# A change to a kernel

A Trainium2 kernel in Tile. Each change is traced through the code before it is run; then its result is given, and at the end why.

## The inputs

From the reference program:

~~~python
D_MODEL = 1024
BATCH = 1
SEQ = 256
DEPTH = 1
SSM_GROUP = 16
SSM_STATE = 64
SSM_WIDTH = D_MODEL // 2
SSM_GROUPS = SSM_WIDTH // SSM_GROUP
HEAD_DIM = 64
N_HEADS = D_MODEL // HEAD_DIM
N_KV = N_HEADS // 4
HPG = N_HEADS // N_KV
ATTN_WIDTH = N_HEADS * HEAD_DIM
KV_WIDTH = N_KV * HEAD_DIM
CMP_BLOCK = 32
CMP_STRIDE = 16
CMP_HIDDEN = 4 * HEAD_DIM
SLC_BLOCK = 64
SLC_TOPK = 16
WINDOW = 512
Q_CHUNK = 64
FORCED_SCORE = 1e4
IN_WIDTH = ATTN_WIDTH + 6 * KV_WIDTH + 3 * N_HEADS + SSM_WIDTH + 2 * D_MODEL
N_GROUPS = 4
EXP_PER_GROUP = 8
N_EXPERTS = N_GROUPS * EXP_PER_GROUP
TOPK_IN_GROUP = 2
D_EXPERT = D_MODEL // 4
MOE_BLOCK = 128
EPS = 1e-6
NEG = -1e30
GRID_W = 64
CTX_LEN = 256
NA_HEADS = 8
NA_WIN_R = 8
NA_WIN_C = 16
GQA_HEADS = 8
GQA_KV_HEADS = 2
Q_BLOCK = 128
ROPE_THETA = 10000.0
N_EXPERTS_2 = 32
TOP_K = 4
D_FF = D_MODEL
SWIGLU_LIMIT = 7.0
SWIGLU_ALPHA = 1.702
EXPERT_BLOCK = 128
NORM_EPS = 1e-6
NA_WIDTH = NA_HEADS * HEAD_DIM
IN_COLS = sum(IN_SPLITS)
def setup_inputs(seed=0):
    out = dict(first_inputs(seed))
    for name, value in second_inputs(seed + 1).items():
        if name != "x":
            out[name + "_2"] = value
    return out
def setup_inputs(seed=0):
    import zlib
    import numpy as np
    out = dict(_drawn_inputs(seed))
    spreads = {}
    factors = {'ada_b': 2.86,
     'norm1_g': 8.0,
     'ssm_lam_re': 8.0,
     'ssm_lam_im': 3.211,
     'ssm_log_dt': 3.302,
     'ssm_b_re': 4.525,
     'ssm_b_im': 6.224,
     'ssm_c_re': 5.281,
     'ssm_c_im': 4.282,
     'nsa_cmp_pos': 8.0,
     'norm2_g': 2.701,
     'moe_b_group': 8.0,
     'moe_b_expert': 7.041,
     'g_pre_mix_2': 2.766,
     'g_post_ffn_2': 4.008,
     'rpb_2': 4.691,
     'g_qnorm_2': 4.212,
     'g_knorm_2': 6.384,
     'b_router_2': 3.074,
     'b_gu_2': 8.0,
     'b_dn_2': 8.0}
    for name, (base, spread) in spreads.items():
        noise = np.random.default_rng([zlib.crc32(name.encode()), seed]).standard_normal(out[name].shape)
        drawn = base * np.exp(spread * noise) if base else spread * noise
        out[name] = __import__('jax').numpy.asarray(drawn.astype(out[name].dtype))
    for name, factor in factors.items():
        out[name] = (out[name] * factor).astype(out[name].dtype)
    return out
~~~

## The kernel

This version passes the check below. Parts that the changes do not touch are left out, as marked.

~~~python
import math
from collections import deque
from contextlib import ExitStack
import numpy as np
import concourse.bass as bass
import concourse.bacc as bacc
import concourse.tile as tile
from concourse import mybir
from concourse.bass import ds
from concourse.bass_utils import run_bass_kernel_spmd
F32 = mybir.dt.float32
I32 = mybir.dt.int32
U32 = mybir.dt.uint32
AF = mybir.ActivationFunctionType
ALU = mybir.AluOpType
AX = mybir.AxisListType
PSUM = bass.MemoryType.PSUM
P = 128
D = 1024
T = 256
NEG = -1e30
NR1 = 3
NR2 = 3
MAGIC = 1.5 * 2.0 ** 23
def shape_constants():
# ... lines 26 to 31 left out
    parts["iota"] = np.tile(np.arange(T), (P, 1))
# ... lines 33 to 54 left out
def bcast(ap, shape):
    return ap.to_broadcast(shape)
def backwards(ap):
    dims = [list(x) for x in ap.ap]
    step, n = dims[-1]
    return bass.AP(tensor=ap.tensor, offset=ap.offset + step * (n - 1), ap=dims[:-1] + [[-step, n]])
class Ring:
    def __init__(self, eng, pieces):
        self.eng = eng
        self.pieces = pieces
        self.index = {key: i for i, (key, _) in enumerate(pieces)}
        self.tiles = {}
        self.free = deque()
        self.limit = {}
        self.loaded = 0
        self.used = 0
    def add(self, pool, n, until=None):
        self.limit[id(pool)] = len(self.pieces) if until is None else self.index[until]
        self.free.extend([pool] * n)
        self._load()
    def _load(self):
        while self.loaded < len(self.pieces):
            self.free = deque(x for x in self.free if self.limit[id(x)] > self.loaded)
            if not self.free:
                break
            pool = self.free.popleft()
            key, loads = self.pieces[self.loaded]
            w = pool.tile([P, 4096], F32, tag="w", name=f"w{self.loaded}")
            for dst, src in loads(w):
                self.eng.dma_start(dst, src)
            self.tiles[key] = (w, pool)
            self.loaded += 1
    def get(self, key):
        return self.tiles[key][0]
    def done(self, n=1):
        for _ in range(n):
            self.free.append(self.tiles[self.pieces[self.used][0]][1])
            self.used += 1
        self._load()
def body(tc, a, off, stop=None, dump=None):
    nc = tc.nc
    with ExitStack() as es:
        _body(tc, nc, a, off, es, stop, dump)
def _body(tc, nc, a, off, es, stop, dump):
    V, S, G, PE = nc.vector, nc.scalar, nc.gpsimd, nc.tensor
    cst = es.enter_context(tc.tile_pool(name="cst", bufs=1, reuse_waits="tile"))
    psum = es.enter_context(tc.tile_pool(name="psum", bufs=1, space=PSUM))
    sm = es.enter_context(tc.tile_pool(name="sm", bufs=4, reuse_waits="tile"))
    def ps(tag, bufs, name=None):
        return psum.tile([P, 512], F32, tag=tag, bufs=bufs, name=name or tag)
    def mmps():
        return ps("mm", 3)
    def trps():
        return ps("tr", 2)
    C = cst.tile([P, sum(v[1] for v in off.values())], F32, name="C")
    def k(key):
        o, n = off[key]
        return C[:, o:o + n]
    def cols(w, c0, n):
        return w.rearrange("(p c) f -> p c f", p=P)[:, :, c0:c0 + n]
    def whole(src_of):
        return src_of
    def piece_cols(w, c0, n):
        return lambda t: [(t[:, :8 * n].rearrange("p (c f) -> p c f", c=8), cols(w, c0, n))]
# ... lines 119 to 122 left out
    def half(tag, v, h):
        pieces.append(((tag, v, h), piece_cols(ada if tag == "ada" else wmod, v * 1024 + h * 512, 512)))
    def win(key, c0, n=512):
        pieces.append((key, piece_cols(w_in, c0, n)))
# ... lines 127 to 149 left out
    def load_nwo(t, j):
        r = t.rearrange("p (g i f) -> p g i f", g=2, i=4)
        return [(r[64 * s:64 * s + 64, gp], nwo[s, :, gp, :, 512 * j:512 * j + 512]) for s in range(2) for gp in range(2)]
# ... lines 153 to 159 left out
    def load_gu1(t, e):
        r = t.rearrange("p (j c f) -> p j c f", j=2, c=8)
        return [(r[:, j], moe1[j][e].rearrange("(p c) f -> p c f", p=P)) for j in range(2)]
    def load_dn1(t, e):
        r = t.rearrange("p (j c f) -> p j c f", j=2, c=2)
        return [(r[:, j], moe1[2][e + j].rearrange("(p c) f -> p c f", p=P)) for j in range(2)]
# ... lines 166 to 197 left out
    ring = Ring(nc.sync, pieces)
    ringp = es.enter_context(tc.tile_pool(name="ring", bufs=5, reuse_waits="tile"))
    x1 = cst.tile([P, 2, D], F32, name="x1")
    sta = es.enter_context(ExitStack())
    pa = sta.enter_context(tc.tile_pool(name="pa", bufs=1, reuse_waits="tile"))
    hcp = es.enter_context(ExitStack())
    phc = hcp.enter_context(tc.tile_pool(name="phc", bufs=1, side="right"))
    hcT = phc.tile([P, 8, T], F32, tag="hc", name="hcT")
    scn = es.enter_context(ExitStack())
    psn = scn.enter_context(tc.tile_pool(name="psn", bufs=1, side="right", reuse_waits="tile"))
    stp = es.enter_context(ExitStack())
    pp = stp.enter_context(tc.tile_pool(name="pp", bufs=1, side="right", reuse_waits="tile"))
    ident = k("ident")
    Q = nc.sync
    def vec_pc(name, src):
        t = cst.tile([P, 8], F32, name="v_" + name)
        Q.dma_start(t, src.rearrange("(p c) -> p c", p=P))
        return t
    lam = pp.tile([16, 2, P], F32, name="lam")
    ldt = pp.tile([16, 2], F32, name="ldt")
    braw = pp.tile([P, 2, 16, 16], F32, name="braw")
    craw = pp.tile([P, 2, 4, 64], F32, name="craw")
    dcol = psn.tile([P, 4], F32, name="dcol")
    cx = pp.tile([P, 2, D], F32, name="cx")
    posr = psn.tile([32, P], F32, name="posr")
    w2 = psn.tile([P, 2, 2, 64], F32, name="w2")
    gkb = cst.tile([P, 64], F32, name="gkb")
    gqb = cst.tile([P, 64], F32, name="gqb")
    ab = cst.tile([P, 6, 8], F32, name="ab")
    bm = cst.tile([P, 6, 8], F32, name="bm_")
# ... lines 228 to 249 left out
    def const_col(v, name):
        t = cst.tile([P, 1], F32, name=name)
        V.memset(t, v)
        return t
# ... lines 254 to 257 left out
    sh3 = cst.tile([P, 8, 2], F32, name="sh3")
    sc3 = cst.tile([P, 8, 2], F32, name="sc3")
    sh4 = cst.tile([P, 8, 1], F32, name="sh4")
    gc = cst.tile([P, 4, 8, 1], F32, name="gc")
    sh2 = cst.tile([P, 8, 1], F32, name="sh2")
    sc2 = cst.tile([P, 8, 1], F32, name="sc2")
    A2 = cst.tile([P, 8], F32, name="A2")
    sc4 = cst.tile([P, 8, 1], F32, name="sc4")
    A4 = cst.tile([P, 8], F32, name="A4")
    iota = k("iota")
    def router_weights(ws, bs, name):
        F = sum(w.shape[1] for w in ws)
        w = cst.tile([P, 8, F], F32, name="rw" + name)
        b = cst.tile([P, F], F32, name="rb" + name)
        o = 0
        for wp, bp in zip(ws, bs):
            f = wp.shape[1]
            Q.dma_start(w[:, :, o:o + f], wp.rearrange("(p c) f -> p c f", p=P))
            Q.dma_start(b[:, o:o + f], bass.AP(tensor=bp.tensor, offset=bp.offset, ap=[[0, P], [1, f]]))
            o += f
        return w, b
    def fold_router(w, b, A, sh):
        F = w.shape[2]
        pt = mmps()
        for c in range(8):
            PE.matmul(pt[:, :F], bcast(sh[:, c], [P, P]), w[:, c, :], start=(c == 0), stop=(c == 7))
        V.tensor_tensor(b, b, pt[:, :F], op=ALU.add)
        G.tensor_tensor(w, w, bcast(A[:, :, None], [P, 8, F]), op=ALU.mult)
# ... lines 286 to 293 left out
    def silu_into(dst, src, n):
        th = sm.tile([P, 8], F32, name="th")
        S.activation(th, src, AF.Tanh, scale=0.5)
        h = sm.tile([P, 8], F32, name="hx")
        V.tensor_scalar(h, src, 0.5, None, op0=ALU.mult)
        V.scalar_tensor_tensor(dst, bcast(th[:, :, None], [P, 8, n]), 1.0, bcast(h[:, :, None], [P, 8, n]),
                               op0=ALU.add, op1=ALU.mult)
    def in_order():
        return tc.manual_schedule(engines={mybir.EngineType.PE, mybir.EngineType.Activation, mybir.EngineType.DVE})
    ordered = es.enter_context(ExitStack())
    ordered.enter_context(in_order())
    cs = cst.tile([P, 8, 32], F32, name="cs")
    silu_into(cs, ctile, 32)
    cs2 = cst.tile([P, 8, 32], F32, name="cs2")
    silu_into(cs2[:, :, 0:16], c2t, 16)
    silu_into(cs2[:, :, 16:32], cct, 16)
    def mod_rows(key, lhs, pool=None):
        w = ring.get(key).rearrange("p (c f) -> p c f", c=8)
        pt = mmps()
        for c in range(8):
            j = c % 4
            PE.matmul(pt[32 * j:32 * j + 32, :], lhs[:, c, :], w[:, c, :], start=(c < 4), stop=(c >= 4), tile_position=(0, 32 * j))
        ring.done()
        rows = (pool or sm).tile([P, 512], F32, tag="modrows", bufs=2 if pool else 1, name="rows")
        S.copy(rows, pt)
        return rows
    def pick(pt, h, rows, sel=None):
        sel = k("ecol") if sel is None else sel
        n = sel.shape[1]
        rv = rows.rearrange("q (p c) -> q c p", c=8)
        for c in range(8):
            PE.matmul(pt[64 * h:64 * h + 64, n * c:n * c + n], rv[:, c, :], sel, start=True, stop=True, tile_position=(0, 64 * h))
    def add_bias(dst, pt, bias):
        n = dst.shape[2]
        V.tensor_tensor(dst, pt[:, :8 * n].rearrange("p (c n) -> p c n", c=8), bcast(bias[:, :, None], [dst.shape[0], 8, n]), op=ALU.add)
    def mod_half(tag, v, h, dst, bias, sel=None):
        r = slice(64 * h, 64 * h + 64)
        pt = trps()
        pick(pt, h, mod_rows((tag, v, h), cs if tag == "ada" else cs2), sel)
        add_bias(dst[r], pt[r], bias[r])
    def mod_pc(tag, v, dst, bias, sel=None):
        for h in range(2):
            mod_half(tag, v, h, dst, bias, sel)
    def expand(cols, dst):
        dv = dst.rearrange("q (p c) -> q c p", c=8)
        for h in range(2):
            pt = mmps()
            for c in range(4):
                PE.matmul(pt[:, P * c:P * c + P], bcast(cols[:, 4 * h + c:4 * h + c + 1], [P, P]), ident, start=True, stop=True)
            S.copy(dv[:, 4 * h:4 * h + 4], pt.rearrange("q (c p) -> q c p", c=4))
    def rstd_of(src, n, name, keep=None):
        pool = keep or sm
        tag = name if keep else ""
        r2 = pool.tile([P, n], F32, tag=f"rt{n}" + tag, name="rt" + name)
        for i in range(n):
            rstd_row(src[:, i], r2[:, i:i + 1], name + str(i))
        return r2
    def rstd_row(src, dst, name):
        ss = sm.tile([P, 2], F32, tag="ss", name="ss" + name)
        for h in range(2):
            S.activation(ps("o", 1), src[:, 512 * h:512 * h + 512], AF.Square, accum_out=ss[:, h:h + 1])
        V.tensor_tensor(ss[:, 0:1], ss[:, 0:1], ss[:, 1:2], op=ALU.add)
        V.tensor_scalar(ss[:, 0:1], ss[:, 0:1], 1.0 / D, 1e-6, op0=ALU.mult, op1=ALU.add)
        G.tensor_tensor(dst, ss[:, 0:1], mhalf, op=ALU.pow)
# ... lines 358 to 371 left out
    ctab = [psn.tile([P, 4, T], F32, tag=f"ct{b}", name=f"ct{b}") for b in range(4)]
    stab = [psn.tile([P, 4, T], F32, tag=f"st{b}", name=f"st{b}") for b in range(4)]
    par = psn.tile([P, 4, 16], F32, name="par")
    BT = psn.tile([P, 4, 2, P], F32, name="BT")
    CT = psn.tile([P, 2, 16, 32], F32, name="CT")
    hT = pa.tile([P, 8, T], F32, name="hT")
    def exact_exp(dst, src, shape, tag):
        def tl(nm, dt=F32):
            return pp.tile(shape, dt, name=f"{tag}_{nm}")
# ... lines 381 to 396 left out
    def sincos(sin_dst, cos_dst, turns, tmp):
        V.tensor_scalar(tmp, turns, MAGIC, -MAGIC, op0=ALU.add, op1=ALU.add)
        V.tensor_tensor(turns, turns, tmp, op=ALU.subtract)
        tp = float(np.float32(2 * math.pi) * np.float32(1 - 2.0 ** -23))
        S.activation(sin_dst, turns, AF.Sin, scale=tp)
        V.scalar_tensor_tensor(tmp, turns, -1.0, turns, op0=ALU.mult, op1=ALU.max)
        S.activation(cos_dst, tmp, AF.Sin, scale=-tp, bias=halfpi[:tmp.shape[0]])
    dt = pp.tile([16, 2], F32, name="dt")
    exact_exp(dt, ldt, [16, 2], "e1")
    prm = pp.tile([16, 4, P], F32, name="prm")
    tmp = pp.tile([16, 8, P], F32, tag="prt", name="prt")
    dtb = bcast(dt[:, :, None], [16, 2, 64])
    def v2(x):
        return x.rearrange("i (s q) -> i s q", s=2)
# ... lines 411 to 437 left out
    def tables(b):
        tn = pp.tile([P, 4, T], F32, tag="tn", bufs=2, name="tn")
        t2 = pp.tile([P, 4, T], F32, tag="t2", bufs=1, name="t2")
        G.tensor_tensor(tn, bcast(k("iota")[:, None, :], [P, 4, T]), bcast(par[:, 1, 4 * b:4 * b + 4, None], [P, 4, T]), op=ALU.mult)
        sincos(stab[b], ctab[b], tn, t2)
    def scan_weights():
        bd = pp.tile([P, 2, 16, 32], F32, tag="prt", name="bd")
        G.memset(bd, 0.0)
        bt = pp.tile([P, 4, 16, 16], F32, tag="t2", bufs=1, name="bt")
        def crb(j):
            return bcast(par[:, 2 + j, :, None], [P, 16, 16])
# ... lines 449 to 469 left out
    sh1 = cst.tile([P, 8, 1], F32, name="sh1")
    sc1 = cst.tile([P, 8, 1], F32, name="sc1")
# ... lines 472 to 488 left out
    A1 = cst.tile([P, 8], F32, name="A1")
# ... lines 490 to 492 left out
    def proj_T(w, c0, pt, o=0, x=None, n=8):
        x = hT if x is None else x
        for c in range(n):
            PE.matmul(pt[:, o:o + T], w[:, c, c0:c0 + 128], x[:, c, :], start=(c == 0), stop=(c == n - 1))
    def proj(w, c0, ncol, pt, n_t, x=None):
        x = hT if x is None else x
        for c in range(8):
            PE.matmul(pt[:, :ncol], x[:, c, 128 * n_t:128 * n_t + 128], w[:, c, c0:c0 + ncol], start=(c == 0), stop=(c == 7))
    def wv(key, c=8):
        w = ring.get(key)
        return w.rearrange("p (c f) -> p c f", c=c)
    tables(0)
    uT = psn.tile([P, 4, T], F32, name="uT")
# ... lines 506 to 521 left out
    pb = sta.enter_context(tc.tile_pool(name="pb", bufs=1, reuse_waits="tile"))
    pw = scn.enter_context(tc.tile_pool(name="pw", bufs=2, side="right", reuse_waits="tile"))
    yT = pa.tile([P, 4, T], F32, name="yT")
    def gelu(dst, src, shape):
        sq = pw.tile([P, 2, T], F32, tag="rot2", bufs=1, name="gsq")[:, 0, :]
        S.activation(sq, src, AF.Square)
        V.tensor_scalar(sq, sq, 0.044715, 1.0, op0=ALU.mult, op1=ALU.add)
        V.tensor_tensor(sq, sq, src, op=ALU.mult)
        S.activation(sq, sq, AF.Tanh, scale=math.sqrt(2.0 / math.pi))
        V.tensor_scalar(sq, sq, 0.5, 0.5, op0=ALU.mult, op1=ALU.add)
        V.tensor_tensor(dst, sq, src, op=ALU.mult)
    def scan_block(b):
        py = ps("o", 1)
        for i4 in range(4):
# ... lines 536 to 543 left out
            t1 = pw.tile([P, 2, T], F32, tag="rot1", bufs=3, name="rot1")
            t2 = pw.tile([P, 2, T], F32, tag="rot2", bufs=1, name="rot2")
# ... lines 546 to 549 left out
            z = pw.tile([P, 2, T], F32, tag="z", name="z")
# ... lines 551 to 553 left out
            s = pw.tile([P, 2, T], F32, tag="rot1", bufs=3, name="s")
# ... lines 555 to 560 left out
        yb = pw.tile([P, T], F32, tag="yb", bufs=1, name="yb")
# ... lines 562 to 578 left out
    def project_q(gp):
        w = wv(("q", gp))
        for i2 in range(2):
            pt = mmps()
            for ii in range(2):
                i = 2 * i2 + ii
                for c in range(8):
                    for s in range(2):
                        PE.matmul(pt[64 * s:64 * s + 64, T * ii:T * ii + T], w[:, c, 256 * s + 64 * i:256 * s + 64 * i + 64], hT[:, c, :],
                                  start=(c == 0), stop=(c == 7), tile_position=(0, 64 * s))
            S.copy(qT[:, 4 * gp + 2 * i2:4 * gp + 2 * i2 + 2, :], pt.rearrange("p (b t) -> p b t", b=2))
        ring.done()
    kz = pb.tile([P, 2, 4, T], F32, name="kz")
    vt = pb.tile([P, 2, 2, T], F32, name="vt")
    kcz = pb.tile([P, 4, 32], F32, name="kcz")
    vcz = pb.tile([P, 4, 4, 64], F32, name="vcz")
    qT = pb.tile([P, 8, T], F32, tag="qT", name="qT")
    gts = pb.tile([P, 2, 48], F32, name="gts")
    G.memset(kz, 0.0)
    G.memset(kcz, 0.0)
    pcp = scn.enter_context(tc.tile_pool(name="pcp", bufs=1, side="right", reuse_waits="tile"))
    pt = trps()
    PE.transpose(pt[:, :32], posr, ident[:32, :32])
    posT = pcp.tile([P, 32], F32, name="posT")
# ... lines 603 to 613 left out
    kx = psn.tile([P, 2, 4, P], F32, tag="ct0", name="kx")
    msc = psn.tile([P, D], F32, tag="st0", name="msc")
# ... lines 616 to 629 left out
    for j in range(4):
        lks.append(pcp.tile([P, 4, 16], F32, name=f"lk{j}"))
# ... lines 632 to 680 left out
    pt_ = att.enter_context(tc.tile_pool(name="patt", bufs=1, side="right", reuse_waits="tile"))
# ... lines 682 to 684 left out
    pcm = pt_.tile([P, 2, 16, 32], F32, name="pcm")
    cneg = pt_.tile([P, 2, 32], F32, name="cneg")
    cmp01 = k("cmp01").rearrange("p (n f) -> p n f", n=2)
    V.tensor_scalar(cneg, cmp01, -NEG, NEG, op0=ALU.mult, op1=ALU.add)
    for n in range(2):
# ... lines 690 to 699 left out
        mx = sm.tile([P, 16], F32, tag="cmx", bufs=2, name="cmx")
# ... lines 701 to 703 left out
        su = sm.tile([P, 16], F32, tag="csu", bufs=2, name="csu")
# ... lines 705 to 709 left out
    pcT = pt_.tile([P, 4, T], F32, name="pcT")
# ... lines 711 to 717 left out
    attnT = pt_.tile([P, 8, T], F32, name="attnT")
    for blk in range(8):
        gp, i = divmod(blk, 4)
        po = ps("o", 1)
        for s in range(2):
# ... lines 723 to 725 left out
            for br in range(2):
# ... lines 727 to 729 left out
                e = pw.tile([P, 384], F32, tag="att_e", bufs=3, name="e")
                mx = sm.tile([P, 2], F32, tag="mx", bufs=4, name="mx")
# ... lines 732 to 734 left out
                su = sm.tile([P, 2], F32, tag="su", bufs=4, name="su")
# ... lines 736 to 745 left out
                eT = pw.tile([P, 384], F32, tag="att_t", bufs=3, name="eT")
                S.copy(eT, pt2[:, :384])
                PE.matmul(out, vt[:, 0, br, 64 * g:64 * g + 64], eT[:, :T], start=(br == 0), stop=False, tile_position=(0, 64 * s))
                PE.matmul(out[:, P:], vt[:, 1, br, 64 * g:64 * g + 64], eT[:, T:], start=False, stop=False, tile_position=(0, 64 * s))
            PE.matmul(out, vcz[:, g, i, :], pcT[:, g, :], start=False, stop=True, tile_position=(0, 64 * s))
        V.tensor_copy(attnT[:, blk, :], po[:, :T])
    if stop == "att":
        nc.sync.dma_start(dump["attnT"], attnT); return
    g1b = sta.enter_context(tc.tile_pool(name="pg1", bufs=1, reuse_waits="tile")).tile([P, D], F32, name="g1b")
    expand(gc[:, 0, :, 0], g1b)
    pm = sta.enter_context(tc.tile_pool(name="pm", bufs=1, reuse_waits="tile"))
    sg = pm.tile([P, 16, T], F32, name="sg")
    for j in range(4):
        if j < 2:
            mod_half("ada", 4, j, sc2, ab[:, 4])
        else:
            mod_half("ada", 5, j - 2, gc[:, 1], ab[:, 5])
        w = wv(("mg", j))
        for b2 in range(2):
# ... lines 765 to 769 left out
            V.tensor_scalar(sg[:, m:m + 2, :], sg[:, m:m + 2, :], 0.5, 0.5, op0=ALU.mult, op1=ALU.add)
        ring.done()
    mod_half("wmod", 0, 0, sh3, bm[:, 0], k("esel"))
    V.scalar_tensor_tensor(A2, sc2[:, :, 0], 1.0, g2n, op0=ALU.add, op1=ALU.mult)
    fold_router(wA1, cb1, A2, sh2)
    ssmT = pm.tile([P, 4, T], F32, name="ssmT")
    w = wv("glu", 8)
    for b2 in range(2):
# ... lines 778 to 780 left out
        th = pt_.tile([P, 2, T], F32, tag="gth", bufs=1, name="gth")
        S.activation(th, pt.rearrange("p (b t) -> p b t", b=2), AF.Tanh, scale=0.5)
        V.tensor_scalar(th, th, 0.5, 0.5, op0=ALU.mult, op1=ALU.add)
        V.tensor_tensor(ssmT[:, 2 * b2:2 * b2 + 2, :], th, yT[:, 2 * b2:2 * b2 + 2, :], op=ALU.mult)
    ring.done()
    mT = pb.tile([P, 8, T], F32, tag="qT", name="mT")
    w = wv("swo", 4)
    for b2 in range(4):
# ... lines 789 to 792 left out
        V.tensor_tensor(mT[:, m:m + 2, :], pt.rearrange("p (b t) -> p b t", b=2), sg[:, 8 + m:10 + m, :], op=ALU.mult)
    ring.done()
    mod_half("wmod", 0, 1, sh3, bm[:, 0], k("esel"))
    for j in range(2):
        w = wv(("nwo", j))
        for b2 in range(2):
# ... lines 799 to 803 left out
            G.tensor_tensor(mT[:, m:m + 2, :], mT[:, m:m + 2, :], sg[:, m:m + 2, :], op=ALU.add)
        ring.done()
        mod_half("wmod", 1, j, sc3, bm[:, 1], k("esel"))
    V.scalar_tensor_tensor(sc3, sc3, 1.0, bcast(gpre[:, :, None], [P, 8, 2]), op0=ALU.add, op1=ALU.mult)
# ... lines 808 to 810 left out
    for n in range(2):
        for j in range(2):
# ... lines 813 to 816 left out
            tm = pt_.tile([P, 512], F32, tag="ytmp", bufs=2, name="ytmp")
            V.tensor_tensor(tm, pt, g1b[:, o], op=ALU.mult)
            V.tensor_tensor(x1[:, n, o], x1[:, n, o], tm, op=ALU.add)
    ring.done(2)
    att.close()
    sta.close()
# ... lines 823 to 825 left out
    ringq = rq.enter_context(tc.tile_pool(name="ringq", bufs=NR1, reuse_waits="tile"))
    ring.add(ringq, NR1, "ka")
    m1 = es.enter_context(ExitStack())
    p1 = m1.enter_context(tc.tile_pool(name="p1", bufs=1, reuse_waits="tile"))
    r1 = es.enter_context(ExitStack())
    pr = r1.enter_context(tc.tile_pool(name="pr", bufs=1, reuse_waits="tile"))
    rstd2 = p1.tile([P, 2], F32, name="rstd2")
    W1 = p1.tile([P, 2, 32], F32, name="W1")
    posm1 = p1.tile([P, 2, 32], F32, name="posm1")
    cnt1 = p1.tile([P, 32], F32, name="cnt1")
    def rs(shape, name, dt=F32):
        return pr.tile(shape, dt, name=name)
    def logits(n, x, rstd, wA, cb, dst):
        F = wA.shape[2]
        xv = x[:, n].rearrange("t (p c) -> t c p", c=8)
        xr = pr.tile([P, 8, P], F32, tag="xr", bufs=2, name="xr")
        for h in range(2):
            pt = trps()
            for c in range(4):
                PE.transpose(pt[:, P * c:P * c + P], xv[:, 4 * h + c, :], ident)
            (S.copy if h else V.tensor_copy)(xr[:, 4 * h:4 * h + 4, :], pt.rearrange("p (c t) -> p c t", c=4))
        rstd_row(x[:, n], rstd[:, n:n + 1], f"l{n}")
        pt = mmps()
# ... lines 849 to 851 left out
    def slots_of(M, posm, cnt):
        pt = trps()
        PE.matmul(pt[:, 0:32], k("before"), M[:, 0], start=True, stop=True)
        PE.matmul(pt[:, 32:64], k("ones"), M[:, 0], start=True, stop=False)
        PE.matmul(pt[:, 32:64], k("before"), M[:, 1], start=False, stop=True)
        PE.matmul(pt[:, 64:96], k("ones"), M[:, 0], start=True, stop=False)
        PE.matmul(pt[:, 64:96], k("ones"), M[:, 1], start=False, stop=True)
        V.scalar_tensor_tensor(posm, pt[:, :64].rearrange("p (n f) -> p n f", n=2), 1.0, M, op0=ALU.add, op1=ALU.mult)
        V.tensor_scalar(posm, posm, -1.0, None, op0=ALU.add)
        V.tensor_copy(cnt, pt[:, 64:96])
    M1 = rs([P, 2, 32], "M1")
    lg = rs([P, 2, 40], "lg")
    for n in range(2):
# ... lines 865 to 875 left out
        V.tensor_copy(f8, i8)
        V.tensor_scalar(goh, iota[:, 0:4], f8[:, 0:1], None, op0=ALU.is_equal)
        V.tensor_scalar(goh, goh, -NEG, NEG, op0=ALU.mult, op1=ALU.add)
        ev = rs([P, 4, 8], f"ev{n}")
# ... lines 880 to 887 left out
        oh = rs([P, 2, 32], f"oh{n}")
        V.tensor_tensor(oh, bcast(iota[:, None, 0:32], [P, 2, 32]), bcast(f8b[:, 0:2, None], [P, 2, 32]), op=ALU.is_equal)
        V.tensor_tensor(M1[:, n], oh[:, 0], oh[:, 1], op=ALU.add)
        V.tensor_scalar(sc[:, 0:1], t8[:, 0:1], -1.0, None, op0=ALU.mult)
# ... lines 892 to 900 left out
    nx1 = p1.tile([1, 8], I32, name="nx1")
    qm = rs([1, 8], "qm")
    V.tensor_reduce(qm, cnt1[0:1, :].rearrange("p (q e) -> p q e", e=4), axis=AX.X, op=ALU.max)
    V.tensor_scalar(qm, qm, 1.0, -1.0, op0=ALU.max, op1=ALU.add)
    V.tensor_copy(nx1, qm)
    V.tensor_scalar(nx1, nx1, 5, None, op0=ALU.arith_shift_right)
    big1 = p1.tile([1, 1], I32, name="big1")
    V.tensor_reduce(big1, nx1, axis=AX.X, op=ALU.max)
    if stop == "r1":
        for nm, t in (("W1", W1), ("posm1", posm1), ("cnt1", cnt1)):
            nc.sync.dma_start(dump[nm], t)
        nc.sync.dma_start(dump["nx1"], nx1)
        return
    r1.close()
    w1s = es.enter_context(ExitStack())
    acc = p1.tile([P, 2, D], F32, name="acc")
    pw1 = w1s.enter_context(tc.tile_pool(name="pw1", bufs=1, reuse_waits="tile"))
    xv1 = x1.rearrange("t n (p c) -> t n c p", c=8)
    def all_tokens(pool, rstd, A, sh):
        hT = pool.tile([P, 8, T], F32, name="hTf")
        for n in range(2):
            xn = pool.tile([P, D], F32, tag="xnf", name="xnf")
# ... lines 923 to 933 left out
    def gather1(q, slots, tag):
        Sm = pw1.tile([P, 2, 4, 32], F32, tag="Sm", name="Sm")
        Sw = pw1.tile([P, 2, 4, 32], F32, tag="Sw", name="Sw")
        e4 = slice(4 * q, 4 * q + 4)
        for n in range(2):
            V.tensor_tensor(Sm[:, n], bcast(posm1[:, n, e4, None], [P, 4, 32]), bcast(slots[:, None, :], [P, 4, 32]), op=ALU.is_equal)
            V.tensor_tensor(Sw[:, n], Sm[:, n], bcast(W1[:, n, e4, None], [P, 4, 32]), op=ALU.mult)
            V.tensor_scalar(Sm[:, n], Sm[:, n], rstd2[:, n:n + 1], None, op0=ALU.mult)
        xT = pw1.tile([P, 8, P], F32, tag="xT" + tag, bufs=1 if tag else 2, name="xT")
        for c2 in range(2):
            pt = ps("sc", 2)
            for cc in range(4):
                c = 4 * c2 + cc
                for n in range(2):
                    PE.matmul(pt[:, P * cc:P * cc + P], xv1[:, n, c, :], Sm[:, n].rearrange("p e s -> p (e s)"),
                              start=(n == 0), stop=(n == 1))
            for cc in range(4):
                c = 4 * c2 + cc
                if cc % 2:
                    S.activation(xT[:, c], pt[:, P * cc:P * cc + P], AF.Identity, scale=A2[:, c:c + 1], bias=sh2[:, c])
                else:
                    V.tensor_scalar(xT[:, c], pt[:, P * cc:P * cc + P], A2[:, c:c + 1], sh2[:, c], op0=ALU.mult, op1=ALU.add)
        pt = trps()
        for n in range(2):
            PE.transpose(pt[:, P * n:P * n + P], Sw[:, n].rearrange("p e s -> p (e s)"), ident)
        sT = pw1.tile([P, 2, P], F32, tag="sT" + tag, bufs=1 if tag else 2, name="sT")
        S.copy(sT, pt[:, :T].rearrange("p (c s) -> p c s", c=2))
        return xT, sT
    def up1(q, xT, tag):
        pg = mmps()
        for c in range(8):
            for j in range(4):
                w = ring.get(("gu1", 4 * q + j)).rearrange("p (j c f) -> p c j f", j=2, c=8)
                PE.matmul(pg[32 * j:32 * j + 32, :].rearrange("p (j f) -> p j f", j=2), xT[:, c, 32 * j:32 * j + 32], w[:, c],
                          start=(c == 0), stop=(c == 7), tile_position=(0, 32 * j))
        act = pw1.tile([P, 256], F32, tag="act", name="act")
        S.activation(act, pg[:, :256], AF.Silu)
        V.tensor_tensor(act, act, pg[:, 256:], op=ALU.mult)
        return act
    def turn1(act, tag):
        pt = trps()
        av = act.rearrange("s (p c) -> s c p", c=2)
        for c in range(2):
            PE.transpose(pt[:, P * c:P * c + P], av[:, c, :], ident)
        aT = pw1.tile([P, 2, P], F32, tag="aT" + tag, name="aT")
        S.copy(aT, pt[:, :T].rearrange("p (c s) -> p c s", c=2))
        return aT
    def down1(q, aT, sT, first):
        for h in range(2):
            pd = mmps()
            for c in range(2):
                for j in range(4):
                    w = ring.get(("dn1", 4 * q + j // 2 * 2)).rearrange("p (j c f) -> p j c f", j=2, c=2)
                    PE.matmul(pd[32 * j:32 * j + 32, :], aT[:, c, 32 * j:32 * j + 32], w[:, j % 2, c, 512 * h:512 * h + 512],
                              start=(c == 0), stop=(c == 1), tile_position=(0, 32 * j))
            y = pw1.tile([P, 512], F32, tag="y1", bufs=2, name="y1")
            S.copy(y, pd)
            for n in range(2):
                pc = ps("sc", 2)
                PE.matmul(pc, sT[:, n, :], y, start=True, stop=True)
                o = acc[:, n, 512 * h:512 * h + 512]
                if first:
                    V.tensor_copy(o, pc)
                else:
                    V.tensor_tensor(o, o, pc, op=ALU.add)
    nxt = gather1(0, iota[:, 0:32], "")
    cxo = es.enter_context(ExitStack())
    pcx = cxo.enter_context(tc.tile_pool(name="pcx", bufs=1, side="right", reuse_waits="tile"))
    kac = pcx.tile([P, 4, T], F32, name="kac")
    vac = pcx.tile([P, 2, 512], F32, name="vac")
    kbc = pcx.tile([P, T], F32, name="kbc")
    vbc = pcx.tile([P, 2, P], F32, name="vbc")
    cxs = es.enter_context(ExitStack())
    pcw = cxs.enter_context(tc.tile_pool(name="pcw", bufs=1, side="right", reuse_waits="tile"))
    def head_norm(pv, nh, grow, dst, pool, tag, scale=1.0):
        sq = pool.tile([P, nh, 64], F32, tag=tag + "sq", name=tag + "sq")
        S.activation(sq, pv, AF.Square)
        ss = pool.tile([P, nh], F32, tag=tag + "ss", name=tag + "ss")
        V.tensor_reduce(ss, sq, axis=AX.X, op=ALU.add)
        V.tensor_scalar(ss, ss, 1.0 / 64, 1e-6, op0=ALU.mult, op1=ALU.add)
        r = pool.tile([P, nh], F32, tag=tag + "r", name=tag + "r")
        G.tensor_tensor(r, ss, bcast(mhalf, [P, nh]), op=ALU.pow)
        V.tensor_tensor(dst, pv, bcast(r[:, :, None], [P, nh, 64]), op=ALU.mult)
        V.scalar_tensor_tensor(dst, dst, scale, bcast(grow[:, None, :], [P, nh, 64]), op0=ALU.mult, op1=ALU.mult)
    def ctx0():
        w = wv(("ctx", 0))
        for b2 in range(2):
            pt = mmps()
            for b in range(2):
                proj_T(w, 128 * (2 * b2 + b), pt, 256 * b, x=hcT)
            S.copy(kac[:, 2 * b2:2 * b2 + 2, :], pt.rearrange("p (b t) -> p b t", b=2))
        ring.done()
    def ctx1():
        w = wv(("ctx", 1))
        for n in range(2):
            pt = mmps()
            proj(w, 0, 512, pt, n, x=hcT)
            S.copy(vac[:, n], pt)
        ring.done()
    def ctx2():
        w = ring.get(("ctx", 2))[:, :2048].rearrange("p (c f) -> p c f", c=8)
        for n in range(2):
            pt = mmps()
            proj(w, 0, 256, pt, n, x=hcT)
            S.copy(vbc[:, n], pt[:, P:T])
            kb_ = pcw.tile([P, 2, 64], F32, tag="kb_", name="kb_")
            head_norm(pt[:, :P].rearrange("p (h d) -> p h d", h=2), 2, gkb, kb_, pcw, "kc")
            pt = trps()
            PE.transpose(pt[:, :P], kb_.rearrange("p h d -> p (h d)"), ident)
            S.copy(kbc[:, P * n:P * n + P], pt[:, :P])
        ring.done()
    for q in range(8):
        if 2 <= q < 5:
            (ctx0, ctx1, ctx2)[q - 2]()
        xT, sT = nxt
        act = up1(q, xT, "")
        if q < 7:
            nxt = gather1(q + 1, iota[:, 0:32], "")
        down1(q, turn1(act, ""), sT, q == 0)
        nv = nc.values_load(nx1[0:1, q:q + 1], min_val=0, max_val=7, skip_runtime_bounds_check_because="at most 256 tokens")
        with tc.If(nv > 0):
            xTx, sTx = gather1(q, iota[:, 32:64], "x")
            down1(q, turn1(up1(q, xTx, "x"), "x"), sTx, False)
        ring.done(6)
    w1s.close()
    cxs.close()
    more = nc.values_load(big1, min_val=0, max_val=7, skip_runtime_bounds_check_because="at most 256 tokens")
    with tc.If(more > 1):
        with tc.tile_pool(name="pf1", bufs=1, reuse_waits="tile") as pf:
            hTf = all_tokens(pf, rstd2, A2, sh2[:, :, 0])
            wov = pf.tile([P, 2, 32], F32, name="wov")
            wtm = pf.tile([P, 2, 32], F32, name="wtm")
            V.scalar_tensor_tensor(wov, posm1, 64.0, W1, op0=ALU.is_ge, op1=ALU.mult)
            with tc.For_i(0, 32, 1) as e:
                for f in range(2):
                    wg = pf.tile([P, 8, 2, P], F32, tag="wg", name="wg")
                    wd = pf.tile([P, D], F32, tag="wd", name="wd")
# ... lines 1071 to 1073 left out
                    for n in range(2):
# ... lines 1075 to 1077 left out
                        av = pf.tile([P, P], F32, tag="fa", name="fa")
# ... lines 1079 to 1082 left out
                        avT = pf.tile([P, P], F32, tag="fat", name="fat")
# ... lines 1084 to 1091 left out
    g2b = p1.tile([P, D], F32, name="g2b")
# ... lines 1093 to 1102 left out
    pk = b2s.enter_context(tc.tile_pool(name="pk", bufs=1, reuse_waits="tile"))
    n0s = es.enter_context(ExitStack())
    pn = n0s.enter_context(tc.tile_pool(name="pn", bufs=1, reuse_waits="tile"))
    fgb = pn.tile([P, D], F32, name="fgb")
# ... lines 1107 to 1114 left out
    xn3 = pn.tile([P, 2, D], F32, name="xn3")
    for n in range(2):
        V.tensor_scalar(xn3[:, n], x1[:, n], r3[:, n:n + 1], None, op0=ALU.mult)
    hT = pk.tile([P, 8, T], F32, tag="hy", name="hT3")
# ... lines 1119 to 1121 left out
    pa2 = pa2s.enter_context(tc.tile_pool(name="pa2", bufs=1, side="right", reuse_waits="tile"))
    btab = pa2.tile([P, 8, 6, 64], F32, name="btab")
# ... lines 1124 to 1130 left out
    kaT = pa2.tile([P, 4, T], F32, name="kaT")
    w = wv("ka")
    for b2 in range(2):
# ... lines 1134 to 1136 left out
        S.copy(kaT[:, 2 * b2:2 * b2 + 2, :], pt.rearrange("p (b t) -> p b t", b=2))
    ring.done()
    qz = phc.tile([P, 4, 2, T], F32, tag="hc", name="qz")
    G.memset(qz, 0.0)
    w = wv("qa")
    for b2 in range(2):
# ... lines 1143 to 1145 left out
        for s in range(2):
            S.activation(qz[64 * s:64 * s + 64, 2 * b2:2 * b2 + 2, s, :].rearrange("p b (n t) -> p b n t", n=2),
                         backwards(pt[64 * s:64 * s + 64].rearrange("p (b n t) -> p b n t", b=2, n=2)), AF.Copy, scale=0.125)
    ring.done()
    va = pa2.tile([P, 2, 512], F32, name="va")
    w = wv("va")
    for n in range(2):
        pt = mmps()
        proj(w, 0, 512, pt, n, x=hT)
        S.copy(va[:, n], pt)
    ring.done()
    def rope(dst, src, nh, n, pool, tag):
        rc = k("rcos")[:, 64 * n:64 * n + 64]
        rsn = k("rsin")[:, 64 * n:64 * n + 64].rearrange("p (f r i) -> p f r i", f=2, r=2)
        t2 = pool.tile([P, nh, 2, 2, 16], F32, tag=tag + "t2", name=tag + "t2")
        sv = src.rearrange("p h (f r i) -> p h f r i", f=2, r=2)
        for r in range(2):
            for f in range(2):
                G.tensor_tensor(t2[:, :, f, r, :], sv[:, :, f, 1 - r, :], bcast(rsn[:, f, r, None, :], [P, nh, 16]), op=ALU.mult)
        V.tensor_tensor(src, src, bcast(rc[:, None, :], [P, nh, 64]), op=ALU.mult)
        V.tensor_tensor(dst, src, t2.rearrange("p h f r i -> p h (f r i)"), op=ALU.add)
    kbz = pa2.tile([P, 2, T], F32, name="kbz")
    kcz2 = pa2.tile([P, 2, T], F32, name="kcz2")
# ... lines 1169 to 1172 left out
    vb = pa2.tile([P, 2, P], F32, name="vb")
    w = ring.get("kvb")[:, :2048].rearrange("p (c f) -> p c f", c=8)
    for n in range(2):
# ... lines 1176 to 1178 left out
        kb_ = pa2.tile([P, 2, 64], F32, tag="kb2_", name="kb2_")
        head_norm(pt[:, :P].rearrange("p (h d) -> p h d", h=2), 2, gkb, kb_, pa2, "kx")
        kr_ = pa2.tile([P, 2, 64], F32, tag="kr_", name="kr_")
# ... lines 1182 to 1184 left out
        for s in range(2):
            S.copy(kbz[64 * s:64 * s + 64, s, P * n:P * n + P], pt[64 * s:64 * s + 64, :P])
    ring.done()
    qbT = pa2.tile([P, 4, T], F32, name="qbT")
    w = wv("qb")
    for n in range(2):
        pt = mmps()
        proj(w, 0, 512, pt, n, x=hT)
        qb_ = pa2.tile([P, 8, 64], F32, tag="qb_", name="qb_")
        head_norm(pt.rearrange("p (h d) -> p h d", h=8), 8, gqb, qb_, pa2, "qx", 0.125)
        qr_ = pa2.tile([P, 4, 2, 64], F32, tag="qr_", name="qr_")
# ... lines 1196 to 1200 left out
        S.copy(qbT[:, :, P * n:P * n + P], pt.rearrange("p (i t) -> p i t", i=4))
    ring.done()
    oaT = pk.tile([P, 4, T], F32, name="oaT")
    obT = pk.tile([P, 4, T], F32, name="obT")
    paw = pa2s.enter_context(tc.tile_pool(name="paw", bufs=2, side="right", reuse_waits="tile"))
    def finish(e, su, n, vals, out, s):
        V.reciprocal(su, su)
        V.tensor_scalar(e, e, su, None, op0=ALU.mult)
        pt2 = trps()
        for j in range(4):
            PE.transpose(pt2[:, P * j:P * j + P], e[:, P * j:P * j + P], ident)
        eT = paw.tile([P, 512], F32, tag="eT", name="eT")
        S.copy(eT, pt2)
        for j in range(4):
            PE.matmul(out, vals[j], eT[:, P * j:P * j + P], start=(j == 0), stop=(j == 3), tile_position=(0, 64 * s))
    def att_a(b):
        po = ps("o", 1)
        for s in range(2):
            h = 2 * b + s
            for n in range(2):
# ... lines 1221 to 1224 left out
                e = paw.tile([P, 512], F32, tag="e", bufs=3, name="e")
                mx = sm.tile([P, 2], F32, tag="mx", bufs=4, name="mx")
                j0 = 0 if n else 2
                V.tensor_tensor_reduce(e[:, :T], pt[:, :T], btab[:, h, j0:j0 + 4, :].rearrange("p j c -> p (j c)"), 1.0, -3e38,
                                       op0=ALU.add, op1=ALU.max, accum_out=mx[:, 0:1])
# ... lines 1230 to 1232 left out
                su = sm.tile([P, 2], F32, tag="su", bufs=4, name="su")
                S.activation(e[:, :T], e[:, :T], AF.Exp, bias=mx[:, 0:1], accum_out=su[:, 0:1])
                S.activation(e[:, T:], pt[:, T:], AF.Exp, bias=mx[:, 0:1], accum_out=su[:, 1:2])
                V.tensor_tensor(su[:, 0:1], su[:, 0:1], su[:, 1:2], op=ALU.add)
                vals = [(va if j < 2 else vac)[:, j % 2, 64 * h:64 * h + 64] for j in range(4)]
                finish(e, su[:, 0:1], n, vals, po[64 * s:64 * s + 64, P * n:P * n + P], s)
        V.tensor_copy(oaT[:, b, :].rearrange("p (n t) -> p n t", n=2), backwards(po[:, :T].rearrange("p (n t) -> p n t", n=2)))
    def att_b(b):
        po = ps("o", 1)
        for s in range(2):
            h = 2 * b + s
            g, i = divmod(h, 4)
            for n in range(2):
# ... lines 1246 to 1249 left out
                e = paw.tile([P, 512], F32, tag="e", bufs=3, name="e")
                mx = sm.tile([P, 2], F32, tag="mx", bufs=4, name="mx")
                V.tensor_reduce(mx[:, 0:1], pt, axis=AX.X, op=ALU.max)
                V.tensor_scalar(mx[:, 0:1], mx[:, 0:1], -1.0, None, op0=ALU.mult)
                su = sm.tile([P, 2], F32, tag="su", bufs=4, name="su")
                S.activation(e, pt, AF.Exp, bias=mx[:, 0:1], accum_out=su[:, 0:1])
                vals = [(vb if j < 2 else vbc)[:, j % 2, 64 * g:64 * g + 64] for j in range(4)]
                finish(e, su[:, 0:1], n, vals, po[64 * s:64 * s + 64, P * n:P * n + P], s)
        V.tensor_copy(obT[:, b, :], po[:, :T])
# ... lines 1259 to 1267 left out
    gtb = pk.tile([P, D], F32, name="gtb")
# ... lines 1269 to 1275 left out
    psg = b2s.enter_context(tc.tile_pool(name="psg", bufs=1, side="right", reuse_waits="tile"))
    sg = psg.tile([P, 16, T], F32, name="sg2")
# ... lines 1278 to 1298 left out
    y = pk.tile([P, 2, D], F32, tag="hy", name="y2")
# ... lines 1300 to 1317 left out
    ringr = es.enter_context(tc.tile_pool(name="ringr", bufs=NR2, reuse_waits="tile"))
    ring.add(ringr, NR2)
    p2 = es.enter_context(tc.tile_pool(name="p2", bufs=1, reuse_waits="tile"))
    acc = p2.tile([P, 2, D], F32, name="acc2")
    W2 = p2.tile([P, 2, 32], F32, name="W2")
    posm2 = p2.tile([P, 2, 32], F32, name="posm2")
    cnt2 = p2.tile([P, 32], F32, name="cnt2")
    nx2 = p2.tile([1, 32], I32, name="nx2")
    bgu = p2.tile([P, 512], F32, name="bgu")
    bdn = p2.tile([64, 512], F32, name="bdn")
# ... lines 1328 to 1330 left out
    pr = r2.enter_context(tc.tile_pool(name="pr2", bufs=1, side="right", reuse_waits="tile"))
    r4 = p2.tile([P, 2], F32, name="r4")
    lg2 = pr.tile([P, 2, 32], F32, name="lg2")
    for n in range(2):
        logits(n, x1, r4, wA2, cb2, lg2[:, n])
    M2 = pr.tile([P, 2, 32], F32, name="M2")
    for n in range(2):
        t8 = pr.tile([P, 8], F32, tag="u8", bufs=2, name="u8")
        i8 = pr.tile([P, 8], U32, tag="j8", bufs=2, name="j8")
        f8 = pr.tile([P, 8], F32, tag="f8", bufs=2, name="f8_")
# ... lines 1341 to 1343 left out
        sc = pr.tile([P, 8], F32, tag="sc8", bufs=2, name="sc8")
# ... lines 1345 to 1348 left out
        oh = pr.tile([P, 4, 32], F32, tag="oh4", bufs=2, name="oh4")
# ... lines 1350 to 1354 left out
    qm2 = pr.tile([1, 32], F32, name="qm2")
# ... lines 1356 to 1358 left out
    big2 = p2.tile([1, 1], I32, name="big2")
# ... lines 1360 to 1368 left out
    pw2 = w2s.enter_context(tc.tile_pool(name="pw2", bufs=1, reuse_waits="tile"))
    xv = x1.rearrange("t n (p c) -> t n c p", c=8)
    G.memset(acc, 0.0)
    def gather2(e, ne, slots, tag):
        w = 64 * ne
        Sm = pw2.tile([P, 2, ne, 64], F32, tag="Sm2" + tag, name="Sm2")
        Sw = pw2.tile([P, 2, ne, 64], F32, tag="Sw2" + tag, name="Sw2")
# ... lines 1376 to 1380 left out
        xT = pw2.tile([P, 8, w], F32, tag="xT2" + tag, bufs=1 if tag else 2, name="xT2")
# ... lines 1382 to 1396 left out
        sT = pw2.tile([w, 2, P], F32, tag="sT2" + tag, bufs=1 if tag else 2, name="sT2")
# ... lines 1398 to 1412 left out
    def act2(pg):
        g = pw2.tile([P, 512], F32, tag="g2", name="g2")
        V.tensor_scalar(g, pg[0], 7.0, None, op0=ALU.min)
        sgm = pw2.tile([P, 512], F32, tag="s2", name="s2")
        S.activation(sgm, g, AF.Sigmoid, scale=1.702)
        l = pw2.tile([P, 512], F32, tag="l2", name="l2")
        V.tensor_scalar(l, pg[1], 7.0, -7.0, op0=ALU.min, op1=ALU.max)
        V.scalar_tensor_tensor(l, l, 1.0, g, op0=ALU.add, op1=ALU.mult)
        V.tensor_tensor(l, l, sgm, op=ALU.mult)
        return l
    def turn2(l):
        pt = trps()
        for i in range(4):
            PE.transpose(pt[:, P * i:P * i + P], l[:, P * i:P * i + P], ident)
        aT = pw2.tile([P, 4, 2, 64], F32, tag="aT2", name="aT2")
        S.copy(aT, pt.rearrange("p (i j s) -> p i j s", i=4, j=2))
        return aT
    def down2(e, aT, y):
        pd = mmps()
        for j in range(2):
            r = 2 * e + j
            PE.matmul(pd[64 * j:64 * j + 64, :], bcast(ident[:64, r:r + 1], [64, 64]), bdn, start=True, stop=False, tile_position=(0, 64 * j))
        for f in range(8):
            w = ring.get(("dn", e, f // 4)).rearrange("p (c f) -> p c f", c=4)[:, f % 4]
            for j in range(2):
                PE.matmul(pd[64 * j:64 * j + 64, :], aT[:, f % 4, f // 4, :], w[:, 512 * j:512 * j + 512], start=False, stop=(f == 7),
                          tile_position=(0, 64 * j))
        for j in range(2):
            S.copy(y[:, 512 * j:512 * j + 512], pd[64 * j:64 * j + 64, :])
    def scatter2(y, sT):
        for n in range(2):
            for h in range(2):
                pc = ps("sc", 2)
                PE.matmul(pc, sT[:, n, :], y[:, 512 * h:512 * h + 512], start=True, stop=True)
                o = acc[:, n, 512 * h:512 * h + 512]
                V.tensor_tensor(o, o, pc, op=ALU.add)
# ... lines 1449 to 1451 left out
    for e in range(32):
        odd = e % 2
        xT, sT = cur
        if not odd:
            y = pw2.tile([P, D], F32, tag="yy2", name="yy2")
# ... lines 1457 to 1465 left out
        nv = nc.values_load(nx2[0:1, e:e + 1], min_val=0, max_val=3, skip_runtime_bounds_check_because="at most 256 tokens")
        with tc.If(nv > 0):
            xTx, sTx = gather2(e, 1, iota[:, 64:128], "x")
            yx = pw2.tile([64, D], F32, tag="yx2", name="yx2")
# ... lines 1470 to 1475 left out
    with tc.If(more > 1):
        with tc.tile_pool(name="pf2", bufs=1, reuse_waits="tile") as pf:
            hTf = all_tokens(pf, r4, A4, sh4[:, :, 0])
            wov = pf.tile([P, 2, 32], F32, name="wov")
            wtm = pf.tile([P, 2, 32], F32, name="wtm")
            V.scalar_tensor_tensor(wov, posm2, 128.0, W2, op0=ALU.is_ge, op1=ALU.mult)
            with tc.For_i(0, 32, 1) as e:
                bd_ = pf.tile([1, D], F32, tag="fbd", name="fbd")
                nc.sync.dma_start(bd_, a["b_dn_2"][0][ds(e, 1), :])
                def add_out(lhs, rhs, n, h):
                    pd = mmps()
                    PE.matmul(pd, lhs, rhs, start=True, stop=True)
                    o = acc[:, n, 512 * h:512 * h + 512]
                    V.scalar_tensor_tensor(o, pd, wov[:, n, 0:1], o, op0=ALU.mult, op1=ALU.add)
# ... lines 1490 to 1492 left out
                for f in range(8):
                    wg = pf.tile([P, 8, 2, P], F32, tag="wg", name="wg")
                    wd = pf.tile([P, D], F32, tag="wd", name="wd")
                    bg = pf.tile([1, 2, P], F32, tag="fbg", name="fbg")
# ... lines 1497 to 1501 left out
                    for n in range(2):
# ... lines 1503 to 1506 left out
                        g = pf.tile([P, P], F32, tag="fg", name="fg")
                        V.tensor_scalar(g, pg[:, :P], 7.0, None, op0=ALU.min)
                        sgm = pf.tile([P, P], F32, tag="fs", name="fs")
                        S.activation(sgm, g, AF.Sigmoid, scale=1.702)
                        l = pf.tile([P, P], F32, tag="fl", name="fl")
# ... lines 1512 to 1516 left out
                        lT = pf.tile([P, P], F32, tag="flt", name="flt")
# ... lines 1518 to 1522 left out
    pe_ = es.enter_context(tc.tile_pool(name="pe", bufs=1, reuse_waits="tile"))
    gt2b = pe_.tile([P, D], F32, name="gt2b")
# ... lines 1525 to 1530 left out
_INS = [
# ... lines 1532 to 1538 left out
def kernel(**inputs):
    nc = bacc.Bacc("TRN2", target_bir_lowering=False, num_devices=1)
    consts, off = shape_constants()
    arrays = {f"in_{n}": np.ascontiguousarray(inputs[n]) for n in _INS}
    arrays["in_consts"] = consts
    aps = {n[3:]: nc.dram_tensor(n, v.shape, mybir.dt.from_np(v.dtype), kind="ExternalInput").ap() for n, v in arrays.items()}
    aps["out"] = nc.dram_tensor("out", (1, T, D), F32, kind="ExternalOutput").ap()
    with tile.TileContext(nc) as tc:
        body(tc, aps, off)
    r = run_bass_kernel_spmd(nc, [arrays], core_ids=[0])
    return r.results[0]["out"]
~~~

## The check

Each version is built for the chip and then run in the instruction-level simulator with its race detector on. The run must end, and the outputs must be finite and agree with the reference within bounds. A version can fail by a data race, a semaphore race, a deadlock, NaN or inf, wrong values, a read of memory that it has not written, or a refusal by the build. The simulator fills memory that was never written with NaN and refuses most reads of bytes that still belong to an earlier tile. Tile gives a tile its slot at its first write; tiles of one tag take their slots in the order in which the code first writes them, while other ready work may be reordered; a deadlock over slots is found when the kernel is built. The race detector takes semaphore waits and drains, with what follows from them, as order. Queue order serves between TensorE's matmuls and transposes, except in the row-tile case below; on another engine it does not order a compute instruction's write after an earlier compute instruction's read, whatever the distance. It also counts as data races, when nothing orders them, two engines on one PSUM bank and 32-partition quadrant, reads included; two matmuls from different row tiles of one tiling mode into one bank and quadrant; and two Pool instructions in which different Q7 cores both read or both write the same 16 partitions, the cores being counted from each operand's start partition. A wait on an engine's compute instruction covers its earlier compute instructions. Most reads of SBUF or PSUM bytes last written under another tensor's name are refused, padding included.

## Change 1, to the kernel above

~~~diff
--- before.py
+++ after.py
@@ -931,7 +931,7 @@
                     V.tensor_scalar(hT[:, cc, P * n:P * n + P], pt[:, P * c:P * c + P], A[:, cc:cc + 1], sh[:, cc:cc + 1],
                                     op0=ALU.mult, op1=ALU.add)
         return hT
-    def gather1(q, slots, tag):
+    def gather1(q, slots, tag, sT=None):
         Sm = pw1.tile([P, 2, 4, 32], F32, tag="Sm", name="Sm")
         Sw = pw1.tile([P, 2, 4, 32], F32, tag="Sw", name="Sw")
         e4 = slice(4 * q, 4 * q + 4)
@@ -956,7 +956,8 @@
         pt = trps()
         for n in range(2):
             PE.transpose(pt[:, P * n:P * n + P], Sw[:, n].rearrange("p e s -> p (e s)"), ident)
-        sT = pw1.tile([P, 2, P], F32, tag="sT" + tag, bufs=1 if tag else 2, name="sT")
+        if sT is None:
+            sT = pw1.tile([P, 2, P], F32, tag="sT", bufs=2, name="sT")
         S.copy(sT, pt[:, :T].rearrange("p (c s) -> p c s", c=2))
         return xT, sT
     def up1(q, xT, tag):
@@ -970,14 +971,12 @@
         S.activation(act, pg[:, :256], AF.Silu)
         V.tensor_tensor(act, act, pg[:, 256:], op=ALU.mult)
         return act
-    def turn1(act, tag):
+    def turn1(act, aT):
         pt = trps()
         av = act.rearrange("s (p c) -> s c p", c=2)
         for c in range(2):
             PE.transpose(pt[:, P * c:P * c + P], av[:, c, :], ident)
-        aT = pw1.tile([P, 2, P], F32, tag="aT" + tag, name="aT")
         S.copy(aT, pt[:, :T].rearrange("p (c s) -> p c s", c=2))
-        return aT
     def down1(q, aT, sT, first):
         for h in range(2):
             pd = mmps()
@@ -1047,14 +1046,20 @@
             (ctx0, ctx1, ctx2)[q - 2]()
         xT, sT = nxt
         act = up1(q, xT, "")
+        aTx = pw1.tile([P, 2, P], F32, tag="aTx", name="aTx")
+        sTx = pw1.tile([P, 2, P], F32, tag="sTx", name="sTx")
+        nv = nc.values_load(nx1[0:1, q:q + 1], min_val=0, max_val=7, skip_runtime_bounds_check_because="at most 256 tokens")
+        with tc.If(nv > 0):
+            turn1(up1(q, gather1(q, iota[:, 32:64], "x", sTx)[0], "x"), aTx)
+        ring.done(4)
         if q < 7:
             nxt = gather1(q + 1, iota[:, 0:32], "")
-        down1(q, turn1(act, ""), sT, q == 0)
-        nv = nc.values_load(nx1[0:1, q:q + 1], min_val=0, max_val=7, skip_runtime_bounds_check_because="at most 256 tokens")
+        aT = pw1.tile([P, 2, P], F32, tag="aT", name="aT")
+        turn1(act, aT)
+        down1(q, aT, sT, q == 0)
         with tc.If(nv > 0):
-            xTx, sTx = gather1(q, iota[:, 32:64], "x")
-            down1(q, turn1(up1(q, xTx, "x"), "x"), sTx, False)
-        ring.done(6)
+            down1(q, aTx, sTx, False)
+        ring.done(2)
     w1s.close()
     cxs.close()
     more = nc.values_load(big1, min_val=0, max_val=7, skip_runtime_bounds_check_because="at most 256 tokens")
~~~

### Trace

1. The hunks, in the diff's order.
 - `gather1` gains `sT=None`.
 - When `sT` is given, `gather1` copies into it. Otherwise it makes a tile of tag "sT", bufs 2. Its PSUM tiles (tags "sc" and "tr") are unchanged, as are the SBUF tags "Sm", "Sw" and "xT"+tag.
 - `turn1` takes its destination `aT` as an argument and no longer makes or returns a tile.
 - In the loop over `q`, `aTx` and `sTx` (pool `pw1`, shape [128, 2, 128], pool bufs 1) are made before the If. `values_load` moves up. A first If runs the overflow's gather, up and turn.
 - `ring.done(4)` follows that If. Then come the next gather, the main turn and down, a second If with the overflow's down, and `ring.done(2)`.

2. `sTx` and `aTx`: who writes them before they are read? With `nv > 0` the first If runs `S.copy(sT, pt[:, :T]...)` into `sTx` and, through `turn1`, `S.copy(aT, ...)` into `aTx`. The second If tests the same `nv` and reads them in `down1(q, aTx, sTx, False)`. With `nv == 0` neither the write nor the read runs. Each copy fills all 128 partitions and 2 x 128 columns from two transposes, so no byte is missing. The read of unwritten memory closes.

3. Slots of `aTx` and `sTx` over the loop. At q = 0 the first write is in the first If and the last read is in the second If. At q = 1 the next write of the same tag comes later than that read in the code. At q = 7 nothing follows. One slot each is enough.

4. Operands. `S.copy` reads PSUM and writes SBUF, as before. The Trainium skill's PSUM page lets ScalarE read PSUM. `down1` receives the same shapes: `aT[:, c, 32*j:32*j+32]` and `sT[:, n, :]`. The `if first` argument stays `q == 0` for the main part, and it still comes before the second If, so `acc` is copied into before it is added to.

5. Tag "sT" with 2 slots. At q = 0, `sT` for q = 0 was made before the loop, and `gather1(1, ...)` takes the second slot. `down1(0)` reads the first. At q = 1, `gather1(2, ...)` takes the first slot, whose reader `down1(0)` lies earlier in the code. The overflow call takes no slot of this tag. Closed.

6. Tags "Sm" and "Sw", one slot each. The overflow gather at q now runs before the gather of q + 1. Each gather's readers (the `xv1` matmuls, the transposes of `Sw`) lie inside that same call, so the slot is free by the next call. "xTx" is written and read within the first If. Closed.

7. The ring. `ring.done(4)` frees `self.pieces[self.used]` four times, which is meant to be the four `("gu1", 4*q + j)`. Both `up1` calls are before it, and both `down1` calls, reading `("dn1", ...)`, come before `ring.done(2)`. That holds if the pieces of each q are listed as four gu1 and then two dn1. The list is built in lines left out, so it is not guessed at. The count, 4 + 2 = 6, equals the old `done(6)`.

8. Tag "act". The line in `up1` is `act = pw1.tile([P, 256], F32, tag="act", name="act")`. The parameter `tag` does not enter the name, and `pw1` was opened with `bufs=1`. So every call of `up1`, main and overflow, shares one slot. Before the change the order was main `up1`, then `turn1(act, "")` as last reader, then the overflow's `up1` in the If. The slot was free by then.

9. Does the new order still free it? At q = 0:
 - `act = up1(q, xT, "")`: `S.activation(act, pg[:, :256], AF.Silu)` takes the slot and `V.tensor_tensor` updates it.
 - In the first If, `up1(q, ..., "x")` makes a second tile of tag "act". Its first write is again the `S.activation`, and it needs the slot.
 - The slot's holder is the main `act`. Its last readers are the transposes `PE.transpose(pt[:, P * c:P * c + P], av[:, c, :], ident)` in `turn1(act, aT)`, which stands after the first If, after `ring.done(4)` and after the next gather.
 
 So the overflow's activation waits for those transposes.

10. Could the transposes be scheduled ahead of the If and so break the cycle? Their destination is `pt = trps()`, tag "tr", 2 slots. Tiles of one tag are first written in code order. The "tr" tiles in that stretch are: the overflow gather's, the overflow `turn1`'s, the next gather's (for q < 7), and then the main `turn1`'s. The overflow `turn1`'s "tr" tile is first written by transposes that read the overflow `act`, so it cannot come before the overflow's activation. The main `turn1` therefore cannot run before the overflow `turn1`, which needs the overflow `act`, which needs the main `turn1` to release the slot. The cycle is closed by data and tags alone. `in_order()` puts PE, Activation and DVE in code order where it is still in force; whether it was closed earlier is in lines left out and is not needed. An If is also one unit, so nothing from outside can be placed inside it.

11. Does it depend on the run-time value `nv`? No. The slot is assigned when the kernel is built, and the body of the If is scheduled whether or not `nv > 0` holds later. An input with no overflow does not avoid it. Tag "mm" has 3 banks, and the main `pg` is read only by the main `up1`'s two lines, so PSUM adds no second wait of this kind.

12. Space: removing "aTx" and "sTx" from the If and making them outside leaves the same tags and sizes, so no growth is seen.

13. Weighing. The overflow tiles, the "sT" slots, the operands and the order on `acc` close. The ring's piece order rests on lines left out. The one-slot tag "act", held by the main tile across the first If while the overflow asks for it, is a wait on a later instruction that holds on every schedule and is met at build time. The forecast is a deadlock over slots, found by the build at q = 0.

Verdict before the run: it deadlocks (chance of passing: 3 in 100).

### Result

The version deadlocked.

~~~text
DeadlockException: Deadlock detected!
Tile qz_5583 (needed by I-5584, InstMemset from kernel.py::1145) is waiting for a slot of tag 'hc' of pool 'phc' (bufs=1); all of that tag's slots are held by hcT_75.
Tile act_3254 (needed by I-3181, BassTileConditionalBlock from kernel.py::1052) is waiting for a slot of tag 'act' (without tag= or offset=, a tile's tag is its name) of pool 'pw1' (bufs=1); all of that tag's slots are held by act_3169.
Tile w43_3261 (needed by I-3262, InstDMACopy from kernel.py::84) is waiting for a slot of tag 'w' of pool 'ring' (bufs=5); all of that tag's slots are held by w35_2767, w36_2819, w37_2832, w38_2903, w39_2906.
Tile w48_3389 (needed by I-3390, InstDMACopy from kernel.py::84) is waiting for a slot of tag 'w' of pool 'ringq' (bufs=3); all of that tag's slots are held by w40_2917, w41_2920, w42_2923.
If the tiles on a line above must be live at the same time, raise bufs= for their tag or give some of them another tag.
  line 1551, in kernel: with tile.TileContext(nc) as tc:
~~~

## Trying a fix

Steps 8 to 10 found this fault: `act_3169` is the main tile holding the slot, and `act_3254` is the overflow's, needed by block I-3181. The `w43`, `w48` and `qz` lines follow from it. Running the main `turn1` before the first If frees the slot without another buffer.

~~~diff
--- before.py
+++ after.py
@@ -1047,4 +1047,6 @@
         xT, sT = nxt
         act = up1(q, xT, "")
+        aT = pw1.tile([P, 2, P], F32, tag="aT", name="aT")
+        turn1(act, aT)
         aTx = pw1.tile([P, 2, P], F32, tag="aTx", name="aTx")
         sTx = pw1.tile([P, 2, P], F32, tag="sTx", name="sTx")
@@ -1055,6 +1057,4 @@
         if q < 7:
             nxt = gather1(q + 1, iota[:, 0:32], "")
-        aT = pw1.tile([P, 2, P], F32, tag="aT", name="aT")
-        turn1(act, aT)
         down1(q, aT, sT, q == 0)
         with tc.If(nv > 0):
~~~

The main transposes now precede the first If, so `act` is free when the overflow asks for it, and "tr" follows the same order. `aT` stays live until the main `down1`; its next writer comes an iteration later, so one slot serves. No tile is added. The remaining risks are the left-out ring order and tiles first written in one If and read in another; both look small. Chance of passing: 86 in 100.

The patched version passed the check.

The run confirms that putting the main `turn1` before the first If removes the wait; the patched version was not run on a chip. The patch cures the fault for the check and adds no tile. It gives up having the main transposes after the overflow's gather and up. `ring.done(4)` still precedes the next gather. A tag of its own for the overflow's tile in `up1` would also let both tiles be live; it would add a slot.

## Why change 1 failed

A tile's slot is free for the next tile of its tag only after its last reader, and an If is scheduled as one unit, so a reader that must run after the If cannot release a slot that the If's body needs. Standing later in the code is not enough by itself, since other ready work may be reordered. Here the main transposes must run later, because their tile of tag "tr" is first written after the overflow `turn1`'s tile of that tag. Before the change `down1(q, turn1(act, ""), sT, q == 0)` stood ahead of the overflow's If, which protected the single slot.

On a chip. The build stops while the instructions are being ordered, so no program exists and nothing reaches a chip.

The trace in hindsight. The forecast of the trace was right, and steps 8 to 10 decided it. The patched version passed with that one cycle removed, so no second fault that the check sees was hidden behind it.

Step 7 rested on the left-out list of ring pieces. The patched version keeps `ring.done(4)` and `ring.done(2)`, and its run raised no objection to that order. Step 10 left open whether `in_order()` was still in force; its cycle did not need that. Step 13 named no second fault.

To carry over. When a change moves a tile's last reader behind the first write of another tile of the same tag, in a conditional block or outside one, check whether the tag's `bufs` allows both to be live, counting the tiles that helpers make. If it does not, check whether anything, such as the order of another tag's tiles or an If as one unit, keeps that reader from running first.
